# A change to a kernel

A Trainium2 kernel in Tile. Each change is traced through the code before it is run; then its result is given, and at the end why.

## The inputs

From the reference program:

~~~python
D_MODEL = 1024
BATCH = 1
SEQ = 256
DEPTH = 2
A_HEADS = 4
A_KEY_DIM = 128
A_VAL_DIM = 128
A_KEY_WIDTH = A_HEADS * A_KEY_DIM
A_WIDTH = A_HEADS * A_VAL_DIM
HGRN_CHUNK = 64
B_WIDTH = D_MODEL - A_WIDTH
B_BLOCKS = 8
B_BLOCK_DIM = B_WIDTH // B_BLOCKS
B_CONV = 4
RG_C = 8.0
C_HEADS = 16
C_HEAD_DIM = D_MODEL // C_HEADS
Q_BLOCK = 128
D_FF = 2816
FFN_CONV = 3
EPS = 1e-6
N_EVEN = (DEPTH + 1) // 2
N_ODD = DEPTH // 2
EVEN_SIZES = (A_KEY_WIDTH, A_KEY_WIDTH, A_WIDTH, A_WIDTH, B_WIDTH, B_WIDTH)
EVEN_IN = sum(EVEN_SIZES)
ODD_SIZES = (D_MODEL, D_MODEL, D_MODEL, C_HEADS)
ODD_IN = sum(ODD_SIZES)
N_MIXERS = 2
N_EVEN_2 = (DEPTH + 1) // 2
N_ODD_2 = DEPTH // 2
MLA_HEADS = 16
QK_NOPE = 64
QK_ROPE = 32
V_DIM = 64
Q_LORA = 384
KV_LORA = 256
MLA_IN = Q_LORA + KV_LORA + QK_ROPE
ROPE_THETA = 10000.0
NEG_INF = -1e30
S5_GROUP = 16
S5_GROUPS = D_MODEL // S5_GROUP
S5_STATE = 64
DT_MIN = 0.001
DT_MAX = 0.1
N_EXPERTS = 8
TOP_K = 2
D_FF_EXPERT = 3584
def setup_inputs(seed=0):
    out = dict(first_inputs(seed))
    for name, value in second_inputs(seed + 1).items():
        if name != "x":
            out[name + "_2"] = value
    return out
def setup_inputs(seed=0):
    import zlib
    import numpy as np
    out = dict(_drawn_inputs(seed))
    spreads = {}
    factors = {'hgrn_lb_logits': 4.924,
     'rg_ba': 8.0,
     'rg_bx': 8.0,
     'ffn_conv_b': 3.364,
     'mix_norm_2': 2.893,
     'mla_q_norm_2': 8.0,
     'mla_kv_norm_2': 5.224,
     's5_lambda_re_2': 64.0,
     's5_lambda_im_2': 26.824,
     's5_log_dt_2': 39.2,
     's5_b_re_2': 59.384,
     's5_b_im_2': 50.248,
     's5_c_re_2': 29.936,
     's5_c_im_2': 51.24,
     'ffn_norm_2': 3.825}
    for name, (base, spread) in spreads.items():
        noise = np.random.default_rng([zlib.crc32(name.encode()), seed]).standard_normal(out[name].shape)
        drawn = base * np.exp(spread * noise) if base else spread * noise
        out[name] = __import__('jax').numpy.asarray(drawn.astype(out[name].dtype))
    for name, factor in factors.items():
        out[name] = (out[name] * factor).astype(out[name].dtype)
    return out
~~~

## The kernel

This version passes the check below. Parts that the changes do not touch are left out, as marked.

~~~python
import math
from contextlib import ExitStack
import numpy as np
import concourse.bass as bass
import concourse.bacc as _bacc
import concourse.tile as tile
from concourse import mybir
from concourse.bass_utils import run_bass_kernel_spmd
F32 = mybir.dt.float32
F32R = mybir.dt.float32r
BF16 = mybir.dt.bfloat16
I32 = mybir.dt.int32
U32 = mybir.dt.uint32
AF = mybir.ActivationFunctionType
ALU = mybir.AluOpType
AX = mybir.AxisListType
PSUM = bass.MemoryType.PSUM
P = 128
T = 256
D = 1024
KC = D // P
DFF = 2816
NFF = DFF // P
EPS = 1e-6
SL = 4
RAWS = 9
UNIT = (3, 4, 5)
WARM = 14
SN = T // SL
BIG = -1.0e30
LN2 = math.log(2.0)
LN2_HI = math.floor(LN2 * 32768) / 32768
LN2_LO = LN2 - LN2_HI
TWO_PI = float(np.float32(2 * math.pi))
def _parts(v, n):
    out = []
    for _ in range(n):
        m, e = math.frexp(v)
        p = math.ldexp(math.floor(m * 4096), e - 12)
        out.append(p)
        v -= p
    return out
INV2PI_PARTS = _parts(1 / (2 * math.pi), 4)
def _cols(v):
    v = np.asarray(v)
    return v.reshape(-1, P).T
class _Pack:
    def __init__(self):
        self.parts, self.at, self.n = [], {}, 0
    def add(self, name, a):
        a = np.ascontiguousarray(a)
        assert a.shape[0] == P and a.ndim == 2, (name, a.shape)
        self.at[name] = (self.n, a.shape[1])
        self.n += a.shape[1]
        self.parts.append(a)
    def array(self):
        return np.ascontiguousarray(np.concatenate(self.parts, axis=1))
def _kpc(w, c):
    k, n = w.shape
    return np.ascontiguousarray(w.reshape(k // P, P, n // c, c).transpose(2, 1, 0, 3))
def _rows(w, kk):
    k, n = w.shape
    return np.ascontiguousarray(w.reshape(k // (P * kk), kk, P, n).transpose(0, 2, 1, 3))
def _pairs(a, b):
    k, n = a.shape
    w = np.stack([a.reshape(k // P, P, n // P, P), b.reshape(k // P, P, n // P, P)], axis=3)
    return np.ascontiguousarray(w.transpose(2, 1, 0, 3, 4))
def _blockdiag(w):
    out = np.zeros((P, 4, P), w.dtype)
    for b in range(8):
        r = (b % 2) * 64
        out[r : r + 64, b // 2, r : r + 64] = w[b]
    return out
def layout(I):
    o = {}
    o["xT"] = np.ascontiguousarray(I["x"][0].T.reshape(KC, P, T).transpose(1, 0, 2))
    pk = _Pack()
    for l in range(2):
        for i in range(4):
            pk.add("ng%d%d" % (l, i), _cols(I["norm_gains"][l, i]))
    for r in range(3):
        pk.add("lb%d" % r, _cols(I["hgrn_lb_logits"][r]))
    pk.add("hgn", _cols(I["hgrn_norm"][0]))
    for k in range(4):
        pk.add("rgcw%d" % k, _cols(I["rg_conv_w"][0, k]))
    for n in ("rg_conv_b", "rg_ba", "rg_bx", "rg_lambda"):
        pk.add(n, _cols(I[n][0]))
    for l in range(2):
        for k in range(3):
            pk.add("fcw%d%d" % (l, k), _cols(I["ffn_conv_w"][l, k]))
        pk.add("fcb%d" % l, _cols(I["ffn_conv_b"][l]))
    fb = np.zeros((P, 1), np.float32)
    fb[:16, 0] = I["fox_f_bias"][0]
    pk.add("foxb", fb)
    for l in range(2):
        pk.add("mixn%d" % l, _cols(I["mix_norm_2"][l]))
        pk.add("ffnn%d" % l, _cols(I["ffn_norm_2"][l]))
    pk.add("qn", _cols(I["mla_q_norm_2"][0]))
    pk.add("kvn", _cols(I["mla_kv_norm_2"][0]))
    pk.add("s5d", _cols(I["s5_d_2"][0].reshape(-1)))
    half = lambda a: a.reshape(32, P).T
    o["s5p"] = np.ascontiguousarray(
        np.stack(
# ... lines 104 to 119 left out
    cst.add("invf", np.tile(inv.astype(np.float32), (P, 1)))
# ... lines 121 to 123 left out
    cst.add("iota", np.tile(ar.astype(np.float32), (P, 1)))
# ... lines 125 to 154 left out
    w = I["s5_w_glu_2"][0]
    o["w_gl"] = _pairs(w[:, :D], w[:, D:])
    bc = np.stack(
        [
# ... lines 159 to 177 left out
    def __init__(self, tiles, per):
        self.tiles, self.per = tiles, per
    def __getitem__(self, ix):
        p, k, *rest = ix
        return self.tiles[k // self.per][(p, k % self.per, *rest)]
class Normed:
    def __init__(self, net, gain):
        self.gain, self.rb = gain, None
        if gain is not None:
            self.hi, self.lo = net.xpair("h")
        self.sums = net.sums()
    def __getitem__(self, n):
        return (self.hi, self.lo)[n]
    def __iter__(self):
        return iter((self.hi, self.lo))
class Net:
    def __init__(self, ctx, tc, i, out, pk_at, cst_at, dbg):
# ... lines 195 to 197 left out
        pool = lambda name, bufs, **k: ctx.enter_context(tc.tile_pool(name=name, bufs=bufs, **k))
# ... lines 199 to 210 left out
        self.ones = self.cp.tile([P, P], F32, name="ones")
        nc.vector.memset(self.ones, 1.0)
        self.eps = self.cp.tile([P, 1], F32, name="eps")
        nc.vector.memset(self.eps, EPS)
        self.cstt = self.cp.tile(list(i["cst"].shape), F32, name="cstt")
        self.ident = self.c("ident")
        self.identb = self.cp.tile([P, P], BF16, name="identb")
        self.amask = self.cp.tile([P, P], BF16, name="amask")
        self.before = self.cp.tile([P, P], BF16, name="before")
        self.onesb = self.cp.tile([P, P], BF16, name="onesb")
        nc.vector.memset(self.onesb, 1.0)
    def start(self):
        nc, i = self.nc, self.i
        self.x = self.act.tile([P, KC, T], F32, name="x", bufs=1)
        self.pkt = self.act.tile(list(i["pk"].shape), F32, name="pkt", bufs=1)
# ... lines 226 to 239 left out
    def c(self, name):
        a, n = self.cst_at[name]
        return self.cstt[:, a : a + n]
    def g(self, name, c=None):
        a, n = self.pk_at[name]
        return self.pkt[:, a : a + n] if c is None else self.pkt[:, a + c : a + c + 1]
    def nm(self, s):
        self.n += 1
        return "%s_%d" % (s, self.n)
    def tl(self, pool, tag, shape, dt=F32, bufs=None):
        return pool.tile(shape, dt, tag=tag, name=self.nm(tag), bufs=bufs)
    def dump(self, name, ap):
        if name in self.dbg:
            self.nc.sync.dma_start(self.dbg[name], ap)
    def mm(self, out, lhsT, rhs, start, stop):
        self.nc.tensor.matmul(out, lhsT, rhs, start=start, stop=stop)
    def weights(self, view, raw=None):
        nc = self.nc
        shape = list(view.shape)
        n = int(np.prod(shape[1:]))
        if raw is None:
            if self.lent:
                pool, tag, bufs = self.lent.pop(0)
            else:
                self.turn_no += 1
                pool, tag, bufs = self.raws[self.turn_no % len(self.raws)], "raw", None
            raw = self.tl(pool, tag, [P, n], bufs=bufs)
            flat = view
            if len(shape) == 3:
                flat = view.rearrange("p a b -> p (a b)")
            elif len(shape) == 4:
                flat = view.rearrange("p a b c -> p (a b c)")
            nc.sync.dma_start(raw, flat)
        pieces = min(d for d in range(1, shape[1] + 1) if shape[1] % d == 0 and n // d <= 1024)
        his, los = [], []
        m, per = n // pieces, shape[1] // pieces
        for q in range(pieces):
            src = raw[:, q * m : (q + 1) * m]
            hi = self.tl(self.whi, "hi", [P, m], F32R)
            lo = self.tl(self.wlo, "lo", [P, m], F32R)
            with ExitStack() as held:
                if self.hold:
                    for ins in self.hold.pop(0):
                        held.enter_context(self.tc.issue_after(ins))
                self.last_lo = self.split(hi, lo, src)
            for out, t in ((his, hi), (los, lo)):
                if len(shape) == 4:
                    t = t.rearrange("p (a b c) -> p a b c", a=per, b=shape[2])
                else:
                    t = t.rearrange("p (a b) -> p a b", a=per)
                out.append(t)
        return _Pieces(his, per), _Pieces(los, per)
    def mm3(self, out, a, b, start, stop):
        (ah, al), (bh, bl) = a, b
        self.mm(out, ah, bh, start, False)
        self.mm(out, ah, bl, False, False)
        self.mm(out, al, bh, False, stop)
    def fm_tile(self, w, x, ms, kc=KC):
        ps = self.tl(self.ps_g, "g", [P, len(ms), T])
        for n, m in enumerate(ms):
            for k in range(kc):
                self.mm3(
                    ps[:, n, :],
                    (m(w[0], k), m(w[1], k)),
                    (x[0][:, k, :], x[1][:, k, :]),
                    k == 0,
                    k == kc - 1,
                )
        return ps
    def split(self, hi, lo, src):
        self.last_hi = self.nc.scalar.activation(hi, src, AF.Copy)
        return self.nc.vector.tensor_sub(lo, src, hi.bitcast(F32))
    def xpair(self, tag, n=KC):
        self.flip = not self.flip
        pool = self.hp if self.flip else self.act
        hi = self.tl(pool, "xh", [P, n, T], F32R, bufs=1)
        lo = self.tl(pool, "xl", [P, n, T], F32R, bufs=1)
        return hi, lo
    def newton(self, y, v, t, scale=1.0):
        nc = self.nc
        nc.vector.tensor_tensor(t, y, y, op=ALU.mult)
        nc.vector.scalar_tensor_tensor(t, t, -0.5 * scale, v, op0=ALU.mult, op1=ALU.mult)
        nc.vector.scalar_tensor_tensor(y, t, 1.5, y, op0=ALU.add, op1=ALU.mult)
    def rsqrt(self, src, width, shape):
        nc = self.nc
        v, y, t = (self.tl(self.tmp, "rs_" + n, shape) for n in "vyt")
        s = self.tl(self.tmp, "rs_s", shape, I32)
        nc.vector.tensor_scalar(v, src, 1.0 / width, EPS, op0=ALU.mult, op1=ALU.add)
        nc.vector.tensor_scalar(s, v.bitcast(I32), 1, None, op0=ALU.logical_shift_right)
        nc.vector.tensor_scalar(y.bitcast(I32), s, -1.0, 1597463007.0, op0=ALU.mult, op1=ALU.add)
        for _ in range(3):
            self.newton(y, v, t)
        return y
    def rstd(self, sums):
        y, t = (self.tl(self.hp, "rw_" + n, [P, T]) for n in "yt")
        self.nc.scalar.activation(y, sums, AF.Abs_reciprocal_sqrt, scale=1.0 / D)
        self.newton(y, sums, t, 1.0 / D)
        return y
    def rsqrt_set(self, after):
        d = self.tl(self.tmp, "rsd", [P, 1])
        self.nc.scalar.activation(d, after, AF.Abs_reciprocal_sqrt, bias=self.eps, scale=0.0)
    def column(self, row, pool=None):
        ps = self.tl(self.ps_m, "m", [P, 2])
        for t in range(2):
            self.mm(ps[:, t : t + 1], row[:, t * P : (t + 1) * P], self.ident[:, 0:1], True, True)
        r = self.tl(self.tmp, "col", [P, 2])
        self.nc.vector.tensor_copy(r, ps)
        return r
    def wide(self, row, n, rows=P):
        return row[:rows].rearrange("p (o t) -> p o t", o=1).to_broadcast([rows, n, T])
    def sums(self):
        return self.tl(self.ps_m, "m", [P, T])
    def sq_tile(self):
        return self.tl(self.hp, "sq", [P, 2, T], bufs=3)
    def sum_pair(self, ps, sq, first, last, eng):
        o = sq[:, 0, :]
        if first:
            self.nc.vector.scalar_tensor_tensor(o, o, D * EPS / P, sq[:, 1, :], op0=ALU.add, op1=ALU.add)
        else:
            eng.tensor_tensor(o, o, sq[:, 1, :], op=ALU.add)
        self.mm(ps, self.ones, o, first, last)
    def order(self, inst, before):
        self.tc.add_manual_dep(
            inst.ins,
            before.ins.name,
            mybir.DependencyInfo(mybir.DependencyClass.NoSync, mybir.DependencyReason.DATA),
            reason="issue order",
        )
    def feed_split(self, h, c):
        nc = self.nc
        x = self.x[:, c, :]
        hi = nc.scalar.activation(h.hi[:, c, :], x, AF.Copy, scale=self.g(h.gain, c))
        if c > 0:
            self.order(hi, h.last)
        h.last = hi
        lo = nc.vector.scalar_tensor_tensor(
            h.lo[:, c, :], x, self.g(h.gain, c), h.hi[:, c, :].bitcast(F32), op0=ALU.mult, op1=ALU.subtract
        )
        if c == KC - 1:
            self.hold = [[], [], [hi.ins, lo.ins], [hi.ins, lo.ins]]
    def feed_sum(self, h, c):
        if c % 2 == 1:
            sq = self.sq_tile()
            self.nc.scalar.activation(sq, self.x[:, c - 1 : c + 1, :], AF.Square)
            self.sum_pair(h.sums, sq, c == 1, c == KC - 1, self.nc.gpsimd)
        if c == KC - 1:
            h.rb = self.rstd(h.sums)
    def feed(self, h, c):
        self.feed_split(h, c)
        self.feed_sum(h, c)
    def postnorm_add(self, acc, gain, nxt):
        with self.tc.tile_pool(name="pn", bufs=4, reuse_waits="tile") as pn, self.tc.high_priority():
            return self.postnorm_add_(pn, acc, gain, nxt)
# ... lines 393 to 396 left out
        def scaled(c):
            nc.scalar.activation(mg[c // 2][:, c % 2, :], acc[c // 2][:, c % 2, :], AF.Copy, scale=self.g(gain, c))
# ... lines 399 to 418 left out
    def acc_banks(self):
        return [self.tl(self.ps_acc, "acc", [P, 2, T]) for _ in range(4)]
    def down(self, acc, w, xs, first, last):
        order = [(kk, m) for kk in range(2) for m in range(KC)]
        if last:
            order.sort(key=lambda o: o[1] // 2)
        for kk, m in order:
            self.mm3(
                acc[m // 2][:, m % 2, :],
                tuple(t[:, kk, m * P : (m + 1) * P] for t in w),
                xs[kk],
                first and kk == 0 and m % 2 == 0,
                last and kk == 1 and m % 2 == 1,
            )
    def even_block(self):
        with self.tc.tile_pool(name="ev", bufs=1, reuse_waits="tile") as ev:
            acc = self.even_mix(ev)
        return self.postnorm_add(acc, "ng01", "ng02")
# ... lines 437 to 459 left out
        def rates():
            self.log1p(sp, z, s, s2)
            nc.vector.tensor_scalar(z, lam, -1.0, 0.0, op0=ALU.mult, op1=ALU.max)
            nc.vector.tensor_tensor(sp, sp, z, op=ALU.add)
            nc.vector.tensor_scalar(sc[:, 0, :], sp, 4.0, None, op0=ALU.mult)
            nc.vector.tensor_scalar(sc[:, 1, :], sp, -8.0, None, op0=ALU.mult)
        return bounds, rates, lb, oml, sc
    def even_mix(self, ev):
# ... lines 468 to 470 left out
        S = [P, 4, T]
        flat = lambda t: t.rearrange("p a b -> p (a b)")
        big = lambda shape=S: self.tl(ev, "e4", shape, bufs=11)
        h = Normed(self, "ng00")
        warm = self.tl(self.ps_acc, "acc", [P, P])
        for _ in range(WARM):
            self.mm(warm, self.ones, self.ones, True, True)
        for c in range(4):
            self.feed_split(h, c)
        ws = {0: self.weights(i["w_ev"][0], self.first)}
        for c in range(4, KC):
            self.feed_split(h, c)
        bd = self.tl(ev, "bd", [P, 8, P])
        nc.sync.dma_start(*self.rest[0])
        ws[1] = self.weights(i["w_ev"][1])
        for dst, src in [self.rest[1], (bd, i["bd"])]:
            nc.sync.dma_start(dst, src)
        bounds, rates, lb, oml, sc = self.even_consts()
        def fm(tile_no):
            w = ws.pop(tile_no) if tile_no in ws else self.weights(i["w_ev"][tile_no])
            return self.fm_tile(w, h, [lambda t, k, m=m: t[:, k, m * P : (m + 1) * P] for m in range(2)])
        def normed(tile_no, out):
            last = nc.vector.tensor_tensor(out, fm(tile_no), self.wide(h.rb, 2), op=ALU.mult)
            return last
# ... lines 495 to 498 left out
        ps = [fm(0)]
# ... lines 500 to 503 left out
        for t in range(2):
            ts = slice(2 * t, 2 * t + 2)
            nc.vector.tensor_tensor(lg[:, ts, :], ps[t], self.wide(h.rb, 2), op=ALU.mult)
            nc.scalar.activation(lg[:, ts, :], lg[:, ts, :], AF.Sigmoid)
        for c in range(4):
            nc.vector.tensor_scalar(lg[:, c, :], lg[:, c, :], oml[:, c : c + 1], lb[:, c : c + 1], op0=ALU.mult, op1=ALU.add)
        nc.scalar.activation(k_t, lg, AF.Identity, bias=self.ones[:, 0:1], scale=-1.0)
        after = self.tc.issue_after
        for t in range(2):
            qs = q_t[:, 2 * t : 2 * t + 2, :]
            late = normed(2 + t, qs)
            sg = self.tl(ev, "sg2", [P, 2, T], bufs=2)
            last = nc.scalar.activation(sg, qs, AF.Sigmoid)
            nc.gpsimd.tensor_tensor(qs, qs, sg, op=ALU.mult)
        nc.vector.tensor_copy(self.identb, self.ident)
        nc.vector.tensor_copy(self.amask, self.c("amask"))
        nc.vector.tensor_copy(self.before, self.c("before"))
# ... lines 521 to 536 left out
        def v_tile(t):
            w = self.weights(i["w_ev"][4 + t])
            ps = self.tl(self.ps_g, "g", [P, 2, 256])
            for tt in range(2):
# ... lines 541 to 554 left out
        for t in range(2):
            ts = slice(2 * t, 2 * t + 2)
            normed(6 + t, gg[:, ts, :])
            nc.scalar.activation(gg[:, ts, :], gg[:, ts, :], AF.Sigmoid)
        kdT = big([P, 2, 512])
        for tt in range(2):
# ... lines 561 to 631 left out
        for c in range(4):
            pr = self.tl(self.ps_m, "m", [P, 2, T])
            self.mm(pr[:, 0, :], bd[:, c, :], xf[:, c, :], True, True)
            self.mm(pr[:, 1, :], bd[:, 4 + c, :], xf[:, c, :], True, True)
            nc.scalar.activation(y8[:, c, :], pr[:, 0, :], AF.Sigmoid, bias=self.g("rg_ba", c))
            last = nc.scalar.activation(ig[:, c, :], pr[:, 1, :], AF.Sigmoid, bias=self.g("rg_bx", c))
        nc.gpsimd.tensor_tensor(ig, ig, xf, op=ALU.mult)
        rr = self.rsqrt(oss, 128, [P, 8])
# ... lines 640 to 651 left out
        for t in range(2):
            normed(10 + t, yb[:, 2 * t : 2 * t + 2, :])
        wo = [self.weights(i["w_eo"][t]) for t in range(2)]
        th, av = big(), big()
        with after(last.ins):
# ... lines 657 to 674 left out
        for t in range(4):
            w = wo[t] if t < 2 else self.weights(i["w_eo"][t])
            self.down(acc, w, [(mh[:, k, :], ml[:, k, :]) for k in (2 * t, 2 * t + 1)], t == 0, t == 3)
        return acc
    def log1p(self, out, z, s, s2):
        nc = self.nc
        nc.vector.tensor_scalar(s, z, 2.0, None, op0=ALU.add)
        nc.vector.reciprocal(s, s)
        nc.vector.tensor_tensor(s, s, z, op=ALU.mult)
        nc.vector.tensor_tensor(s2, s, s, op=ALU.mult)
        nc.vector.tensor_scalar(out, s2, 2.0 / 15.0, 2.0 / 13.0, op0=ALU.mult, op1=ALU.add)
        for k in (11, 9, 7, 5, 3, 1):
            nc.vector.tensor_tensor(out, out, s2, op=ALU.mult)
            nc.vector.tensor_scalar(out, out, 2.0 / k, None, op0=ALU.add)
        nc.vector.tensor_tensor(out, out, s, op=ALU.mult)
    def ffn(self, h, w_up, w_down, act, side={}):
        i = self.i
        with self.tc.tile_pool(name="ff", bufs=2, reuse_waits="tile") as ff:
            acc = self.acc_banks()
            held = {}
            def downs(t):
                w = self.weights(i[w_down][t])
                self.down(acc, w, [held.pop(2 * t), held.pop(2 * t + 1)], t == 0, t == NFF // 2 - 1)
            for j in range(NFF):
                w = self.weights(i[w_up][j])
                ps = self.fm_tile(w, h, [lambda t, k, m=m: t[:, k, m, :] for m in range(2)])
                ge = act(ff, j, ps)
                if j == NFF - 1:
# ... lines 703 to 740 left out
    def swiglu(self, h, nxt, side={}):
        nc = self.nc
        def act(ff, j, ps):
            hr = self.tl(ff, "hr", [P, 2, T])
            nc.vector.tensor_tensor(hr, ps, self.wide(h.rb, 2), op=ALU.mult)
            ge = self.tl(ff, "ge", [P, T])
            nc.scalar.activation(ge, hr[:, 0, :], AF.Silu)
            nc.vector.tensor_tensor(ge, ge, hr[:, 1, :], op=ALU.mult)
            return ge
        acc = self.ffn(h, "w_su", "w_sd", act, side)
        return self.plain_add(acc, nxt)
    def plain_add(self, acc, nxt):
        with self.tc.high_priority():
            return self.plain_add_(acc, nxt)
    def plain_add_(self, acc, nxt):
        nc = self.nc
        h = Normed(self, nxt)
        for c in range(KC):
            nc.vector.tensor_tensor(self.x[:, c, :], self.x[:, c, :], acc[c // 2][:, c % 2, :], op=ALU.add)
            self.feed(h, c)
        return h
# ... lines 762 to 788 left out
    def attend_values(self, ap, vt, hd, po, p, dg):
        nc = self.nc
        pt = self.tl(self.ps_m, "m", [P, 384])
        for b, t in ((0, 0), (1, 1), (2, 1)):
            self.mm(pt[:, b * P : (b + 1) * P], p[:, b * P : (b + 1) * P], dg[:, t, :], True, True)
        pts = self.tl(ap, "pts", [P, 384])
        nc.scalar.activation(pts, pt, AF.Copy)
        r = slice(64 * (hd % 2), 64 * (hd % 2) + 64)
        self.mm(po[r, :], vt[:, 0, hd * 64 : hd * 64 + 64], pts[:, 0:256], True, False)
        self.mm(po[r, 128:256], vt[:, 1, hd * 64 : hd * 64 + 64], pts[:, 256:384], False, True)
    def attend_pairs(self, ap, qa, ka, vt, kd, o, f=None):
        held = {}
        def step(j):
            if j < KC:
                held[j] = [self.attend_probs(ap, qa, ka, kd, hd, f) for hd in (2 * j, 2 * j + 1)]
            if j - 1 in held:
                po = self.tl(self.ps_g, "g", [P, T])
                for b, (p, dg) in enumerate(held.pop(j - 1)):
                    self.attend_values(ap, vt, 2 * (j - 1) + b, po, p, dg)
                self.split(o[0][:, j - 1, :], o[1][:, j - 1, :], po)
        return step
    def out_proj(self, acc, name, o, t):
        w = self.weights(self.i[name][t])
        self.down(acc, w, [tuple(a[:, k, :] for a in o) for k in (2 * t, 2 * t + 1)], t == 0, t == 3)
    def fox(self, h):
        nc = self.nc
        i = self.i
        with self.tc.tile_pool(name="fx", bufs=2, reuse_waits="tile") as ap:
# ... lines 817 to 820 left out
            nc.gpsimd.memset(ka[64:66], 1.0)
            w = self.weights(i["w_of"])
            fl = self.tl(self.ps_g, "g", [16, T])
            for k in range(KC):
                self.mm3(fl, tuple(a[:, k, :] for a in w), tuple(a[:, k, :] for a in h), k == 0, k == KC - 1)
            S = [16, T]
# ... lines 827 to 847 left out
            for t in range(4):
                w = self.weights(i["w_ov"][t])
                ps = self.tl(self.ps_g, "g", [P, 2, 256])
                for tt in range(2):
# ... lines 852 to 863 left out
            for j in range(KC):
                w = self.weights(i["w_oqk"][j])
                ps = self.fm_tile(w, h, [lambda t, k, m=m: t[:, k, m, :] for m in range(2)])
                for b in range(2):
                    r = slice(64 * b, 64 * b + 64)
# ... lines 869 to 878 left out
    def rint_sub(self, out, v, t):
        nc = self.nc
        M = 12582912.0
        nc.vector.tensor_scalar(t, v, M, M, op0=ALU.add, op1=ALU.subtract)
        nc.vector.tensor_tensor(out, v, t, op=ALU.subtract)
    def turns(self, out, ang, shape, hi_terms=4, lo_terms=3):
        nc = self.nc
        mk = lambda n, dt=F32: self.tl(self.tmp, "tn" + n, shape, dt, bufs=1)
        hi, lo, v, t, f = mk("h"), mk("l"), mk("v"), mk("t"), mk("f")
        nc.vector.tensor_scalar(hi.bitcast(I32), ang.bitcast(I32), -4096, None, op0=ALU.bitwise_and)
# ... lines 889 to 896 left out
    def sin_cos(self, sn, cs, trn, shape):
        nc = self.nc
        v = self.tl(self.tmp, "tnv", shape, bufs=1)
        t = self.tl(self.tmp, "tnt", shape, bufs=1)
        nc.scalar.activation(sn, trn, AF.Sin, scale=TWO_PI)
        nc.vector.tensor_scalar(v, trn, 0.25, None, op0=ALU.add)
        self.rint_sub(v, v, t)
        nc.scalar.activation(cs, v, AF.Sin, scale=TWO_PI)
# ... lines 905 to 917 left out
    def rope_tables(self):
        nc = self.nc
        self.rope = []
        for f in range(2):
# ... lines 922 to 929 left out
            tab = self.act.tile([P, T], F32, name="rope%d" % f, bufs=1)
            nc.vector.tensor_copy(tab, ps)
            self.rope.append(tab)
    def rotate(self, ap, tag, n, rows, a, b, oa, ob):
        nc = self.nc
        S = [rows, n, T]
        sn, cs = (self.wide(t, n, rows) for t in self.rope)
        t1 = self.tl(ap, tag, S)
        t2 = self.tl(ap, tag, S)
        nc.vector.tensor_tensor(t1, a, cs, op=ALU.mult)
        nc.vector.tensor_tensor(t2, b, sn, op=ALU.mult)
        nc.vector.tensor_tensor(oa, t1, t2, op=ALU.subtract)
        nc.vector.tensor_tensor(t1, b, cs, op=ALU.mult)
        nc.vector.tensor_tensor(t2, a, sn, op=ALU.mult)
        nc.vector.tensor_tensor(ob, t1, t2, op=ALU.add)
    def mla(self, h):
# ... lines 946 to 948 left out
        with self.tc.tile_pool(name="ml", bufs=2, reuse_waits="tile") as ap:
# ... lines 950 to 977 left out
            for t in range(2):
                w = self.weights(i["w_mi"][t])
                ps = self.fm_tile(w, h, [lambda t, k, m=m: t[:, k, m * P : (m + 1) * P] for m in range(2)])
                for m in range(2):
                    lat(ps[:, m, :], 2 * t + m)
            w = self.weights(i["w_mi2"])
            ps = self.fm_tile(w, h, [lambda t, k: t[:, k, 0:P]])
            lat(ps[:, 0, :], 4)
            kp = self.tl(self.ps_g, "g", [32, T])
# ... lines 987 to 1006 left out
            nc.vector.tensor_scalar(rq, rq, scale, None, op0=ALU.mult)
            w = self.weights(i["w_uqr"])
            ms = lambda r: [lambda t, k, m=m: t[:, k, m * P : (m + 1) * P] for m in r]
            pa = self.fm_tile(w, c, ms((0, 1)), 3)
            pb = self.fm_tile(w, c, ms((2, 3)), 3)
            ab = self.tl(ap, "cg", [P, 2, 2, T])
            nc.scalar.activation(ab[:, 0], pa, AF.Copy)
# ... lines 1014 to 1027 left out
            for n in range(2):
                w = self.weights(i["w_uv"][n])
                for tt in range(2):
                    ps = self.tl(self.ps_g, "g", [P, 512])
# ... lines 1032 to 1042 left out
            for t in range(4):
                wq = self.weights(i["w_uqn"][t])
                wk = self.weights(i["w_uk"][t])
                pq = self.fm_tile(wq, c, ms((0, 1)), 3)
                pk = self.fm_tile(wk, ckv, ms((0, 1)), 2)
                for m in range(2):
                    for b in range(2):
# ... lines 1050 to 1062 left out
    def acc_exp(self, out, v, shape):
        nc = self.nc
        mk = lambda n, dt=F32: self.tl(self.tmp, "ex" + n, shape, dt, bufs=1)
        n, r, t, p = mk("n"), mk("r"), mk("t"), mk("p", I32)
        M = 12582912.0
# ... lines 1068 to 1091 left out
    def s5_coeffs(self):
        nc = self.nc
        S = [P, 32]
        mk = lambda n: self.tl(self.tmp, "s5" + n, S, bufs=1)
        self.apow = self.act.tile([P, 3, 2, 32], F32, name="apow", bufs=1)
        self.gam = self.act.tile([P, 2, 32], F32, name="gam", bufs=1)
        self.kk = self.act.tile([P, 8, SL, 16], F32, name="kk", bufs=1)
        self.rho = self.act.tile([P, 32], F32, name="rho", bufs=1)
        self.turn = self.act.tile([P, 32], F32, name="turn", bufs=1)
# ... lines 1101 to 1129 left out
    def s5_tables(self, pool, work):
        nc = self.nc
        S = [P, 32]
        C = self.cosn = self.tl(pool, "cosn", [P, 32, SN], bufs=1)
# ... lines 1134 to 1137 left out
        self.sin_cos(ph[:, 1, :], ph[:, 0, :], self.turn, S)
        bc = lambda a, m: a.rearrange("p (j o) -> p j o", o=1).to_broadcast([P, 32, m])
        m = 1
        while m < SN:
# ... lines 1142 to 1160 left out
    def s5_unit(self, pool, c):
# ... lines 1162 to 1164 left out
        nc.gpsimd.dma_start(bc.rearrange("p a j h -> p a (j h)"), self.i["s5bc"][c])
        co = lambda t, n: t[:, j].rearrange("p (j o) -> p j o", o=1).to_broadcast([P, 4, n])
        ap = lambda k, n: (co(self.apow[:, k, 0, :], n), co(self.apow[:, k, 1, :], n))
        fl = lambda t: t.rearrange("p j k h -> p j (k h)")
        halves = [slice(64 * b, 64 * b + 64) for b in range(2)]
        g = self.tl(pool, "gg", [P, 2, 4, SL, 16])
# ... lines 1171 to 1190 left out
        for k, dst, src in ((0, slice(1, 2), slice(0, 1)), (1, slice(2, 4), slice(0, 2)), (2, slice(4, 5), slice(0, 1))):
# ... lines 1192 to 1201 left out
            )
        gp = self.tl(pool, "gp", [P, 2, 4, SL, 2, 16], bufs=2)
        hp = self.tl(pool, "hp", [P, 2, 4, SL, 2, 16])
        for t in (gp, hp):
            nc.gpsimd.memset(t, 0.0)
        for b, r in enumerate(halves):
            for ri in range(2):
                nc.gpsimd.tensor_copy(gp[r, ri, :, :, b, :], g[r, ri])
                nc.gpsimd.tensor_copy(hp[r, ri, :, :, b, :], h[r, ri, :, 1:, :])
        nc.gpsimd.dma_start(self.fd[c], hp.rearrange("p i j k b o -> p i j k (b o)"))
        return gp, h
    def s5_unit_pe(self, pool, c, gp, h):
        nc = self.nc
        ps = self.tl(self.ps_m, "m", [P, SL, 16])
        for jj in range(4):
            r = slice(32 * jj, 32 * jj + 32)
            for ri in range(2):
                self.mm(
                    ps[r].rearrange("p k o -> p (k o)"),
                    gp[:, ri, jj, SL - 1].rearrange("p b h -> p (b h)"),
                    h[:, ri, jj, 0:SL, :].rearrange("p k o -> p (k o)"),
                    ri == 0,
# ... lines 1224 to 1227 left out
        for q in range(2):
            ps = self.tl(self.ps_m, "m", [P, 2, 2, P])
            for jj in range(2):
                for ri in range(2):
                    nc.tensor.transpose(ps[:, jj, ri, :], gp[:, ri, 2 * q + jj].rearrange("p s b h -> p (s b h)"), self.ident)
            nc.scalar.activation(ets[:, 2 * q : 2 * q + 2], ps, AF.Copy)
        nc.gpsimd.dma_start(self.et[c], ets)
    def s5_units(self, pool, cs, end=None):
        held = {}
        def unit(c):
            held[c] = self.s5_unit(pool, c)
        side = {}
        for n, c in enumerate(cs):
            side[UNIT[0] + UNIT[1] * n] = lambda c=c: unit(c)
            side[UNIT[0] + UNIT[1] * n + UNIT[2]] = lambda c=c: self.s5_unit_pe(pool, c, *held.pop(c))
        if end:
            side[19] = end
        return side
    def s5(self, h):
        nc = self.nc
        i = self.i
        with self.tc.tile_pool(name="s5", bufs=2, reuse_waits="tile") as sp:
# ... lines 1250 to 1253 left out
            S = [P, KC, 16]
# ... lines 1255 to 1261 left out
            def project(t):
                w = self.weights(i["w_s5"][t])
                ps = self.fm_tile(w, h, [lambda t, k, m=m: t[:, k, m * P : (m + 1) * P] for m in range(2)])
                cs = slice(2 * t, 2 * t + 2)
                for m in range(2):
# ... lines 1267 to 1272 left out
                U = self.tl(sp, "U", [P, 2, 4, SN])
# ... lines 1274 to 1277 left out
            def inner(c, ks, first, last):
                if "W%d" % c not in pcs:
                    W = self.tl(sp, "W", [P, SL, P], bufs=4)
# ... lines 1281 to 1287 left out
                W = pcs["W%d" % c]
# ... lines 1289 to 1295 left out
            S = [P, 2, 4, SN]
            t1 = self.tl(sp, "xt1", S, bufs=1)
            nc.gpsimd.memset(t1, 0.0)
            def enter(c):
                et = self.tl(sp, "et", [P, 4, 2, P], bufs=3)
                nc.gpsimd.dma_start(et, self.et[c])
                pool, tag = ((self.ps_m, "m"), (self.ps_g, "g"))[c % 2]
                pe = self.tl(pool, tag, S)
                for jj in range(4):
                    for ri in range(2):
                        self.mm(pe[:, ri, jj, :], et[:, jj, ri, :], Us[c // 2][:, c % 2, jj, :], True, True)
                return pe
            def recur(c, pe):
                js = slice(4 * c, 4 * c + 4)
                bc = lambda t: t[:, js].rearrange("p (o j) n -> p o j n", o=1).to_broadcast(S)
                cs, sn = bc(self.cosn), bc(self.sinn)
                ro = self.tl(sp, "ro", [P, 4, SN])
# ... lines 1313 to 1331 left out
                X = self.tl(sp, "X", S)
# ... lines 1333 to 1350 left out
            def finish(c):
                yg = self.tl(sp, "sg", [P, T])
                nc.scalar.activation(
                    yg.rearrange("p (n s) -> p n s", s=SL),
                    pcs[c // 2][:, c % 2, :].rearrange("p (s n) -> p n s", n=SN),
                    AF.Gelu_apprx_tanh,
                )
                self.split(yh[:, c, :], yl[:, c, :], yg)
            Us, Es, Xs, done = {}, {}, {}, []
            def tail(c):
                outer(c, Xs.pop(c))
                if c % 2 == 1:
                    for d in (c - 1, c):
                        inner(d, [SL - 1], False, d == c)
                        del pcs["W%d" % d]
                    done.extend((c - 1, c))
            for t in range(3):
                Us[t] = project(t)
            for c in range(2):
                Es[c] = enter(c)
            Us[3] = project(3)
            last = None
            for c in range(KC):
                with ExitStack() as held:
                    if last is not None:
                        held.enter_context(self.tc.issue_after(last.ins))
                    Xs[c], last = recur(c, Es.pop(c))
                if c + 2 < KC:
                    Es[c + 2] = enter(c + 2)
                if c % 2 == 0:
                    for d in (c, c + 1):
                        inner(d, range(SL - 1), d == c, False)
                with self.tc.issue_after(last.ins):
                    while done:
                        finish(done.pop(0))
                if c >= 1:
                    tail(c - 1)
            tail(KC - 1)
            for c in done:
                finish(c)
            return yh, yl
    def glu(self, gp, y):
        nc = self.nc
        rt = self.rt
        wr = self.tl(gp, "wr", [P, KC, 8])
        nc.gpsimd.dma_start(wr, self.i["w_rt"])
        gr = self.tl(gp, "gr", [P, D], bufs=1)
        nc.gpsimd.dma_start(gr, self.i["mgn"].to_broadcast([P, D]))
        gain = self.g("ffnn1").rearrange("p (k e) -> p k e", e=1).to_broadcast([P, KC, 8])
        nc.gpsimd.tensor_tensor(wr, wr, gain, op=ALU.mult)
        hh = self.tl(rt, "hth", [P, 2, D], F32R)
        hl = self.tl(rt, "htl", [P, 2, D], F32R)
        xo = self.tl(rt, "xo", [P, 2, D])
        lp = self.tl(self.ps_acc, "acc", [P, 2, 8])
        ss = self.tl(self.ps_m, "m", [P, 2])
        def token_major(p):
            ps = self.tl(self.ps_acc, "acc", [P, 2, 2, P])
            for t in range(2):
                for c in range(2):
                    nc.tensor.transpose(ps[:, t, c, :], self.x[:, 2 * p + c, t * P : (t + 1) * P], self.ident)
            sl = slice(2 * p * P, 2 * p * P + 2 * P)
            ps = ps.rearrange("p t c k -> p t (c k)")
            nc.scalar.activation(xo[:, :, sl], ps, AF.Copy)
            hn = self.tl(gp, "hn", [P, 2, 2 * P], bufs=2)
            eng = nc.gpsimd if p == 3 else nc.vector
            eng.tensor_tensor(
                hn, xo[:, :, sl], gr[:, sl].rearrange("p (o k) -> p o k", o=1).to_broadcast([P, 2, 2 * P]), op=ALU.mult
            )
            self.turned = nc.scalar.activation(hh[:, :, sl], hn, AF.Copy)
            eng.tensor_tensor(hl[:, :, sl], hn, hh[:, :, sl].bitcast(F32), op=ALU.subtract)
        for j in range(KC):
            w = self.weights(self.i["w_gl"][j])
            ps = self.fm_tile(w, y, [lambda t, k, m=m: t[:, k, m, :] for m in range(2)])
            sg = self.tl(gp, "sg", [P, T], bufs=2)
            nc.scalar.activation(sg, ps[:, 1, :], AF.Sigmoid)
            nc.vector.tensor_tensor(sg, sg, ps[:, 0, :], op=ALU.mult)
            x = self.x[:, j, :]
            nc.vector.tensor_tensor(x, x, sg, op=ALU.add)
            for t in range(2):
                self.mm(lp[:, t, :], x[:, t * P : (t + 1) * P], wr[:, j, :], j == 0 and t == 0, j == KC - 1 and t == 1)
            sq = self.tl(gp, "sq", [P, T], bufs=2)
            nc.scalar.activation(sq, x, AF.Square)
            for t in range(2):
                self.mm(
                    ss[:, t : t + 1], sq[:, t * P : (t + 1) * P], self.ones[:, 0:1], j == 0 and t == 0, j == KC - 1 and t == 1
                )
            if j % 2 == 1:
                token_major(j // 2)
        return self.route(lp, ss, hh, hl, xo)
    def route(self, lg, ss, hh, hl, xo):
        nc = self.nc
        mp = self.rt
        S = [P, 2, 8]
        mk = lambda n, s=S: self.tl(mp, "rt" + n, s, bufs=1)
        eq, oh1, oh2, lg2 = mk("eq"), mk("o1"), mk("o2"), mk("l2")
        m, ix = mk("m", [P, 2, 2]), mk("ix", [P, 2, 1])
        io = self.c("iota")[:, 0:8].rearrange("p (t e) -> p t e", t=1).to_broadcast(S)
        def first(oh, src, n):
            nc.vector.tensor_reduce(m[:, :, n : n + 1], src, axis=AX.X, op=ALU.max)
            nc.vector.tensor_tensor(eq, src, m[:, :, n : n + 1].to_broadcast(S), op=ALU.is_lt)
            nc.vector.scalar_tensor_tensor(eq, eq, 8.0, io, op0=ALU.mult, op1=ALU.add)
            nc.vector.tensor_reduce(ix, eq, axis=AX.X, op=ALU.min)
            nc.vector.tensor_tensor(oh, io, ix.to_broadcast(S), op=ALU.is_equal)
        first(oh1, lg, 0)
        nc.vector.scalar_tensor_tensor(lg2, oh1, -3.0e38, lg, op0=ALU.mult, op1=ALU.add)
        first(oh2, lg2, 1)
        sel, selb = mk("sl"), self.tl(mp, "rtsb", S, BF16)
        nc.vector.tensor_tensor(selb, oh1, oh2, op=ALU.add)
        nc.vector.tensor_tensor(sel, oh1, oh2, op=ALU.add)
        pos = mk("ps")
        ps = self.tl(self.ps_g, "g", [P, 2, 8])
        self.mm(ps[:, 0, :], self.before, selb[:, 0, :], True, False)
        self.mm(ps[:, 1, :], self.before, selb[:, 1, :], False, False)
        self.mm(ps[:, 1, :], self.onesb, selb[:, 0, :], False, True)
        nc.vector.scalar_tensor_tensor(pos, ps, 1.0, sel, op0=ALU.add, op1=ALU.mult)
        self.routed = nc.vector.tensor_scalar(pos, pos, 1.0, None, op0=ALU.subtract)
        with self.tc.issue_after(self.routed.ins):
            comb = self.gates(mk, S, ss, m, oh1, oh2)
        return hh, hl, xo, pos, comb, selb
    def gates(self, mk, S, ss, m, oh1, oh2):
        nc = self.nc
        rc = self.rsqrt(ss, D, [P, 2])
        g = mk("g", [P, 2, 2])
        nc.vector.tensor_tensor(g[:, :, 1:2], m[:, :, 1:2], m[:, :, 0:1], op=ALU.subtract)
        for t in range(2):
            nc.scalar.activation(g[:, t, 1:2], g[:, t, 1:2], AF.Exp, scale=rc[:, t : t + 1])
        nc.vector.tensor_scalar(g[:, :, 0:1], g[:, :, 1:2], 1.0, None, op0=ALU.add)
        nc.vector.reciprocal(g[:, :, 0:1], g[:, :, 0:1])
        nc.vector.tensor_tensor(g[:, :, 1:2], g[:, :, 1:2], g[:, :, 0:1], op=ALU.mult)
        comb = mk("cb", [P, 2, 8, 2])
        nc.vector.tensor_tensor(oh1, oh1, g[:, :, 0:1].to_broadcast(S), op=ALU.mult)
        nc.vector.tensor_tensor(oh2, oh2, g[:, :, 1:2].to_broadcast(S), op=ALU.mult)
        nc.vector.tensor_tensor(comb[:, :, :, 0], oh1, oh2, op=ALU.add)
        nc.vector.tensor_copy(comb[:, :, :, 1], rc.rearrange("p (t e) -> p t e", e=1).to_broadcast(S))
        return comb
    def count(self, selb):
        nc = self.nc
        ps = self.tl(self.ps_g, "g", [P, 8])
        self.mm(ps, self.onesb, selb[:, 0, :], True, False)
        self.mm(ps, self.onesb, selb[:, 1, :], False, True)
        cnt = self.tl(self.rt, "rtct", [P, 1])
        nc.vector.tensor_reduce(cnt, ps, axis=AX.X, op=ALU.max)
        cnti = self.tl(self.rt, "rtci", [P, 1], I32)
        nc.vector.tensor_copy(cnti, cnt)
        return cnti
    def expert_picks(self, mp, e0, base, r):
        nc = self.nc
        pe = self.tl(mp, "pe", [P, 2, 2, P], F32R, bufs=1)
        at = r[3][:, :, e0 : e0 + 2]
        if base:
            rel = self.tl(mp, "rel", [P, 2, 2])
            nc.vector.tensor_scalar(rel, at, float(base), None, op0=ALU.subtract)
            at = rel
        S = [P, 2, 2, P]
        io = self.c("iota").rearrange("p (a b c) -> p a b c", a=1, b=1).to_broadcast(S)
        at = at.rearrange("p a (b c) -> p a b c", c=1).to_broadcast(S)
        self.picked = nc.vector.tensor_tensor(pe, io, at, op=ALU.is_equal)
        xg = [self.tl(mp, "xg", [P, 2, KC, P], F32R, bufs=3) for _ in range(2)]
        return pe, xg
# ... lines 1510 to 1541 left out
    def expert_ffn(self, mp, base, e, xg, gs, hooks, final):
        nc = self.nc
        i = self.i
        py = [self.tl(self.ps_g, "g", [P, 512]) for _ in range(2)]
        hts = {}
        def downs(c):
            ht = hts.pop(c)
            for q in range(2):
                w = self.weights(i["w_md"][e, 2 * c + q])
                order = [(kk, n) for kk in range(2) for n in range(2)]
                if final and c == 6 and q == 1:
# ... lines 1553 to 1562 left out
        after = self.tc.issue_after
        pend = None
        def turned(c, pt):
            th = self.tl(mp, "th", [P, 4, P], F32R)
            tl_ = self.tl(mp, "tl", [P, 4, P], F32R)
            self.split(th, tl_, pt)
            hts[c] = (th, tl_)
        for c in range(7):
            gu = []
            for t in range(2):
                ps = self.tl(self.ps_acc, "acc", [P, 512])
                for kh in range(2):
                    with ExitStack() as held:
                        if (base, e, c, t, kh) == (0, 0, 0, 0, 1):
                            held.enter_context(after(self.turned.ins))
                            held.enter_context(after(self.picked.ins))
                        w = self.weights(i["w_me"][e, c, t, kh])
                    if pend is not None:
                        with after(self.last_lo.ins), after(self.last_hi.ins):
# ... lines 1582 to 1609 left out
    def expert_gate(self, mp, py, gs):
        out = []
        pair = self.tl(mp, "y", [P, 2, 2, 512], F32R, bufs=1)
        for n in range(2):
            y = self.tl(mp, "hc", [P, 512])
            yh, yl = pair[:, n, 0], pair[:, n, 1]
            self.nc.vector.tensor_scalar(y, py[n], gs[:, 0:1], None, op0=ALU.mult)
            self.split(yh, yl, y)
            out.append((yh, yl))
        return out
    def expert_scatter(self, mp, y, pet, xo, ss=None):
        nc = self.nc
        for n in range(2):
            for t in range(2):
                sl = slice(512 * n, 512 * n + 512)
                ps = self.tl(self.ps_m, "m", [P, 512])
                self.mm(ps, pet[:, t, :], y[n][0], True, False)
                self.mm(ps, pet[:, t, :], y[n][1], False, True)
                nc.vector.tensor_tensor(xo[:, t, sl], xo[:, t, sl], ps, op=ALU.add)
                if ss is not None:
                    dum = self.tl(mp, "hc", [P, 512])
                    nc.scalar.activation(dum, xo[:, t, sl], AF.Square, accum_out=ss[:, n, t : t + 1])
    def experts(self, mp, base, r, out):
# ... lines 1633 to 1636 left out
        def fetch(e0):
            picks = self.expert_picks(mp, e0, base, r)
            steps = [lambda q=q: self.expert_gather(picks, r, q) for q in range(4)]
            return steps + [lambda: queue.extend(self.expert_spread(mp, picks, e0, r))]
        for step in fetch(0):
            step()
        for e in range(8):
            hooks = {}
            if pend is not None:
                hooks[0] = lambda p=pend: self.expert_scatter(mp, p[0], p[1], xo)
            if e % 2 == 1 and e < 7:
                for n, step in enumerate(fetch(e + 1)):
# ... lines 1649 to 1654 left out
    def moe(self, r, out):
        nc = self.nc
        with self.tc.tile_pool(name="moe", bufs=2, reuse_waits="tile") as mp:
            xo = r[2]
            cnt = self.count(r[5])
            self.experts(mp, 0, r, out)
            n = nc.values_load(cnt[0:1, 0:1], min_val=0, max_val=T)
            with self.tc.If(n > P):
                self.experts(mp, P, r, out)
    def finish(self, mp, xo, ss, out):
        nc = self.nc
        fg = self.tl(mp, "xg", [P, D], bufs=3)
        nc.sync.dma_start(fg, self.i["fng"].to_broadcast([P, D]))
        v, y, u = (self.tl(self.tmp, "fr" + k, [P, 2], bufs=1) for k in "vyu")
        nc.vector.scalar_tensor_tensor(v, ss[:, 0], D * EPS, ss[:, 1], op0=ALU.add, op1=ALU.add)
        nc.scalar.activation(y, v, AF.Abs_reciprocal_sqrt, scale=1.0 / D)
        self.newton(y, v, u, 1.0 / D)
        for t in range(2):
            o = self.tl(mp, "xg", [P, D], bufs=3)
            nc.vector.scalar_tensor_tensor(o, xo[:, t, :], y[:, t : t + 1], fg, op0=ALU.mult, op1=ALU.mult)
            nc.sync.dma_start(out[t * P : (t + 1) * P], o)
def mixers(n, tc, upto):
# ... lines 1677 to 1681 left out
    with tc.tile_pool(name="c0", bufs=1, reuse_waits="tile") as cp:
# ... lines 1683 to 1693 left out
    with tc.tile_pool(name="s5p", bufs=1, reuse_waits="tile") as sp:
# ... lines 1695 to 1702 left out
    with tc.tile_pool(name="s5t", bufs=2, reuse_waits="tile") as st:
        with tc.tile_pool(name="s5p", bufs=1, reuse_waits="tile") as sp:
            s = n.swiglu(s, "mixn1", n.s5_units(sp, [4, 5, 6, 7], lambda: n.s5_tables(st, sp)))
        n.dump("xd0", n.x)
        if upto < 6:
            return
        return n.s5(s)
def dense(ctx, n, tc, upto):
    with tc.tile_pool(name="hp", bufs=2, reuse_waits="tile") as n.hp:
# ... lines 1712 to 1715 left out
    n.rt = ctx.enter_context(tc.tile_pool(name="rt", bufs=1, side="right", reuse_waits="tile"))
    n.tmp = n.rt
    rm = ctx.enter_context(tc.tile_pool(name="rawm", bufs=RAWS, side="right", reuse_waits="tile"))
    with tc.tile_pool(name="gl", bufs=2, reuse_waits="tile") as gp:
        r = n.glu(gp, y)
    n.raws = [rm] * RAWS + n.raws * 3
    n.turn_no = -1
    n.dump("xc1", n.x)
    return r
def build(tc, i, out, pk_at, cst_at, dbg=None, upto=99):
    with ExitStack() as ctx:
        n = Net(ctx, tc, i, out, pk_at, cst_at, dbg or {})
        with tc.tile_pool(name="act", bufs=2) as n.act:
            n.start()
            r = dense(ctx, n, tc, upto)
        if upto >= 7:
            n.moe(r, out)
def kernel(**I):
    I = {k: np.asarray(v) for k, v in I.items()}
    arrays, pk_at, cst_at = layout(I)
    nc = _bacc.Bacc("TRN2", target_bir_lowering=False, num_devices=1)
    ins = {
        k: nc.dram_tensor(k, list(v.shape), mybir.dt.from_np(v.dtype), kind="ExternalInput").ap() for k, v in arrays.items()
    }
    out = nc.dram_tensor("out", [T, D], F32, kind="ExternalOutput").ap()
# ... lines 1741 to 1747 left out
~~~

## The check

Each version is built for the chip and then run in the instruction-level simulator with its race detector on. The run must end, and the outputs must be finite and agree with the reference within bounds. A version can fail by a data race, a semaphore race, a deadlock, NaN or inf, wrong values, a read of memory that it has not written, or a refusal by the build. The simulator fills memory that was never written with NaN and refuses most reads of bytes that still belong to an earlier tile. Tile gives a tile its slot at its first write; tiles of one tag take their slots in the order in which the code first writes them, while other ready work may be reordered; a deadlock over slots is found when the kernel is built.

## Change 1, to the kernel above

~~~diff
--- before.py
+++ after.py
@@ -24,7 +24,7 @@
 EPS = 1e-6
 SL = 4
 RAWS = 9
-UNIT = (3, 4, 5)
+UNIT = (2, 4, 5)
 WARM = 14
 SN = T // SL
 BIG = -1.0e30
~~~

### Trace

1. The diff has one hunk. `UNIT = (3, 4, 5)` becomes `UNIT = (2, 4, 5)`. The printed reader is `s5_units`, which uses `UNIT[0]`, `UNIT[1]` and `UNIT[2]` as keys of the dictionary `side`. No shape, tag, pool or bank changes. What moves is the loop trip at which `s5_unit` (Pool queue work, tags `gg`, `gp`, `hp`, DRAM `self.fd[c]`) and `s5_unit_pe` (PSUM tag `m`, DRAM `self.et[c]`) are traced.

2. Keys of the old version, with four groups. `side[UNIT[0] + UNIT[1] * n]` gives 3, 7, 11, 15. `side[UNIT[0] + UNIT[1] * n + UNIT[2]]` gives 8, 12, 16, 20. Then `if end: side[19] = end` adds 19. These are nine distinct keys, and all are below `NFF` = 2816 // 128 = 22.

3. Keys of the new version. For n = 0: unit at 2, PE part at 7. For n = 1: 6 and 11. For n = 2: 10 and 15. For n = 3: 14 and 19. Within the loop these eight keys are distinct.

4. Does the interleaving hurt the `gp` slots, which have `bufs=2`? The new order is unit 0 (2), unit 1 (6), PE 0 (7), unit 2 (10), PE 1 (11), unit 3 (14), PE 2 (15). Each third `gp` tile is first written after the PE part of the tile two earlier has been traced, as in the order 3, 7, 8, 11, 12 before. At most two are held at once, so two slots serve them, and no slot cycle arises here.

5. Is `side[19]` still free when `end` arrives? The printed call is `n.swiglu(s, "mixn1", n.s5_units(sp, [4, 5, 6, 7], lambda: n.s5_tables(st, sp)))`. It has four groups and a true `end`. At n = 3, c = 7, the loop stores `side[19] = lambda c=c: self.s5_unit_pe(pool, c, *held.pop(c))`. After the loop `side[19] = end` replaces that value. A dictionary holds one value per key, so the PE part for c = 7 is discarded. The body of `ffn` that consumes `side` is partly left out, but it cannot call an entry that no longer exists.

6. What did that call write? Its last printed line is `nc.gpsimd.dma_start(self.et[c], ets)`, which for c = 7 is the DRAM block `self.et[7]`. It also computes a PSUM tile of shape `[P, SL, 16]` whose use is among the left-out lines; `self.kk` of shape `[P, 8, SL, 16]` is a plausible destination, but that is not settled by the print. `s5_unit(7)` still runs at trip 14, so `self.fd[7]` is written.

7. Is there another writer of `self.et[7]`? In the printed lines `self.et` appears as a destination only in `s5_unit_pe`, and `s5_unit_pe` is called only from the lambda in `s5_units`. The first set of groups is called from the left-out part of `mixers`; the `et` contents of groups 4 to 7 come from the printed call. Group 7 has no writer in view.

8. Is it read? In `s5` the loop runs `if c + 2 < KC: Es[c + 2] = enter(c + 2)`. At c = 5 this is `enter(7)`, since 7 < 8. There `nc.gpsimd.dma_start(et, self.et[c])` copies `self.et[7]` into the SBUF tile `et`. At c = 6 the condition is 8 < 8 and false, so c = 5 is the trip that meets it.

9. What do the bytes hold? They were never written, and such memory is filled with NaN. The copy itself covers the whole SBUF tile `et`. Then `self.mm(pe[:, ri, jj, :], et[:, jj, ri, :], ...)` for jj 0 to 3 and ri 0 to 1 reads that tile for `pe`. `recur(7, Es.pop(7))` takes `pe` into the state, and from there the path goes through `tail(7)` to `pcs`, `yh` and the model output.

10. Could the fault appear earlier as a race or a hang? The removed DMA takes its semaphore increments with it, and Tile generates its waits from the traced code, so no wait is left without its producer. The moved `s5_tables` keeps trip 19.

11. Weighing. The colliding key is certain on every schedule, and the first printed consumer of the missing data is the load of `self.et[7]`. The root is a read of unwritten DRAM. The described mechanism does not refuse such a read but fills it with NaN, so the visible failure is expected to be NaN on the way, in the matmuls of `enter(7)`. A report naming the unwritten read itself is the nearest alternative.

Verdict before the run: it produces NaN or inf (chance of passing: 3 in 100).

### Result

The version read memory that it had not written, or went out of bounds.

~~~text
RuntimeError: Attempt to read data for sbuf tensor kk_2876 (id: 349) accessed memory that's partially uninitialized
~~~

## Trying a fix

Step 5 found this fault: `side[19] = end` discards the PE part of group 7. The message names SBUF tensor kk_2876, partially uninitialized, likely `self.kk` of step 6, whose block 7 lost its writer. Both calls need keys; 20 is free and was consumed before.

~~~diff
--- before.py
+++ after.py
@@ -1242,5 +1242,5 @@
             side[UNIT[0] + UNIT[1] * n + UNIT[2]] = lambda c=c: self.s5_unit_pe(pool, c, *held.pop(c))
         if end:
-            side[19] = end
+            side[20] = end
         return side
     def s5(self, h):
~~~

With four groups the keys become 2, 6, 10, 14, then 7, 11, 15, 19, and 20 for `end`: nine distinct keys below 22, so both `self.kk` and `self.et[7]` regain their likely and printed writers. The groups keep their earlier trips. The new risk is order: `s5_tables` now follows the last PE part, where slots or space in left-out lines could matter. No tile is added, and the unit's tiles have their last use earlier, so this risk is small. Chance of passing: 94 in 100.

The patched version passed the check.

The run confirms that the nine calls fit on nine keys, with the groups one trip earlier as the change set out; nothing was run on a chip. The patch cures the fault. It gives up the old order, in which `end` came one trip before the last PE part, and moves `s5_tables` from trip 19 to 20. That the lost call writes block 7 of `self.kk` stays a guess at left-out lines.

## Why change 1 failed

The deciding rule, one value per dictionary key, comes from the code; the refusal of the unwritten read comes from the message. Before the change `UNIT[0]` = 3 put the last PE part at key 3 + 12 + 5 = 20, clear of the fixed 19. A chip would be harmed too: `self.et[7]`, and likely block 7 of `self.kk`, are never written, so the code leaves the model working from stale bytes (not run).

The trace in hindsight. The forecast was not right about the symptom: it expected NaN, and the run stopped on a refused SBUF read. The cause was right; steps 3 and 5 decided it and hold.

Step 11 is false in "the visible failure is expected to be NaN on the way"; the report was an uninitialized read. Its sentence "The root is a read of unwritten DRAM" is false as well, since the message names an SBUF tensor. The sentence "The described mechanism does not refuse such a read but fills it with NaN" reads the check too narrowly: the check lists a read of memory that the version has not written as a failure of its own, and here the SBUF read was refused. Step 10 says "The moved `s5_tables` keeps trip 19", but it was at 19 before, so the change did not move it.

Step 6 named `self.kk` as plausible while resting on left-out lines; the message supports it. Step 7's remark on the first groups also rests on the left-out part of `mixers`. The `self.et[7]` gap was a second effect of the same lost call; the patched version traces that write at key 19.

To carry over. When a change shifts computed keys of a dictionary of scheduled steps, list every key, the fixed ones included, and check for a collision. For a lost step, follow its SBUF results as well as its DRAM results, since the simulator may refuse an unwritten SBUF read before any NaN is reported.
